# A change to a kernel

A Trainium2 kernel in Tile. Each change is traced through the code before it is run; then its result is given, and at the end why.

## The inputs

From the reference program:

~~~python
D_MODEL = 1024
BATCH = 1
SEQ = 512
DEPTH = 2
N_MIXERS = 2
N_REC_LAYERS = (DEPTH + 1) // 2
N_ATT_LAYERS = DEPTH // 2
EPS = 1e-6
D_RNN = D_MODEL
RG_BLOCKS = 4
RG_BW = D_RNN // RG_BLOCKS
CONV_W = 4
RG_C = 8.0
H_ATT = 16
D_QK = 64
D_V = 64
D_LAT = 128
H_IDX = 8
D_IDX = 64
TOPK_MAX = 256
Q_BLOCK = 128
ATT_SCALE = D_QK ** -0.5
IDX_W_SCALE = (H_IDX ** -0.5) * (D_IDX ** -0.5)
ATT_IN_SPLITS = [H_ATT * D_QK,
                 H_ATT * D_QK + D_LAT,
                 H_ATT * D_QK + D_LAT + H_IDX * D_IDX,
                 H_ATT * D_QK + D_LAT + H_IDX * D_IDX + D_IDX]
ATT_IN_DIM = ATT_IN_SPLITS[-1] + H_IDX
NUM_BUCKETS = 32
MAX_DISTANCE = 128
MAX_EXACT = NUM_BUCKETS // 2
D_FF = 4 * D_MODEL
kernel_name = "hybrid_rglru_dsa_sqrelu_trunk"
_drawn_inputs = setup_inputs
def setup_inputs(seed: int = 0) -> dict:
    key = jax.random.key(seed)
    ks = jax.random.split(key, 24)
    nr, na, L = N_REC_LAYERS, N_ATT_LAYERS, DEPTH
    f32 = jnp.float32
    def nrm(k, shape, scale):
        return jax.random.normal(k, shape, f32) * scale
    u = jax.random.uniform(ks[10], (nr, D_RNN), f32, 0.9, 0.999)
    return {
        "x": jax.random.normal(ks[0], (BATCH, SEQ, D_MODEL), f32),
        "norm_mix_g": 1.0 + nrm(ks[1], (L, D_MODEL), 0.02),
        "norm_mlp_g": 1.0 + nrm(ks[2], (L, D_MODEL), 0.02),
        "final_norm_g": 1.0 + nrm(ks[3], (D_MODEL,), 0.02),
        "rec_w_in": nrm(ks[4], (nr, D_MODEL, 2 * D_RNN), D_MODEL ** -0.5),
        "rec_conv_w": nrm(ks[5], (nr, CONV_W, D_RNN), CONV_W ** -0.5),
        "rec_conv_b": nrm(ks[6], (nr, D_RNN), 0.01),
        "rec_w_a": nrm(ks[7], (nr, RG_BLOCKS, RG_BW, RG_BW), RG_BW ** -0.5),
        "rec_b_a": nrm(ks[8], (nr, D_RNN), 0.01),
        "rec_w_x": nrm(ks[9], (nr, RG_BLOCKS, RG_BW, RG_BW), RG_BW ** -0.5),
        "rec_b_x": nrm(ks[11], (nr, D_RNN), 0.01),
        "rec_lambda": jnp.log(u) - jnp.log1p(-u),
        "rec_w_out": nrm(ks[12], (nr, D_RNN, D_MODEL), D_RNN ** -0.5),
        "att_w_in": nrm(ks[13], (na, D_MODEL, ATT_IN_DIM), D_MODEL ** -0.5),
        "att_kv_norm_g": 1.0 + nrm(ks[14], (na, D_LAT), 0.02),
        "att_w_uk": nrm(ks[15], (na, H_ATT, D_QK, D_LAT), D_LAT ** -0.5),
        "att_w_uv": nrm(ks[16], (na, H_ATT, D_LAT, D_V), D_LAT ** -0.5),
        "att_w_o": nrm(ks[17], (na, H_ATT * D_V, D_MODEL), (H_ATT * D_V) ** -0.5),
        "rel_bias": nrm(ks[18], (NUM_BUCKETS, H_ATT), 0.2),
        "mlp_w_up": nrm(ks[19], (L, D_MODEL, D_FF), D_MODEL ** -0.5),
        "mlp_w_down": nrm(ks[20], (L, D_FF, D_MODEL), D_FF ** -0.5),
    }
def setup_inputs(seed=0):
    import zlib
    import numpy as np
    out = dict(_drawn_inputs(seed))
    spreads = {}
    factors = {'norm_mix_g': 3.211,
     'final_norm_g': 2.981,
     'rec_conv_b': 2.992,
     'rec_b_a': 8.0,
     'rec_b_x': 8.0,
     'att_kv_norm_g': 8.0,
     'rel_bias': 3.512}
    for name, (base, spread) in spreads.items():
        noise = np.random.default_rng([zlib.crc32(name.encode()), seed]).standard_normal(out[name].shape)
        drawn = base * np.exp(spread * noise) if base else spread * noise
        out[name] = __import__('jax').numpy.asarray(drawn.astype(out[name].dtype))
    for name, factor in factors.items():
        out[name] = (out[name] * factor).astype(out[name].dtype)
    return out
~~~

## The kernel

This version passes the check below. Parts that the changes do not touch are left out, as marked.

~~~python
import math
from contextlib import ExitStack
import numpy as np
import concourse.bass as bass
import concourse.tile as tile
from concourse import mybir
from concourse.masks import make_identity
from concourse._compat import with_exitstack
F32 = mybir.dt.float32
F32R = mybir.dt.float32r
BF16 = mybir.dt.bfloat16
AF = mybir.ActivationFunctionType
ALU = mybir.AluOpType
P = 128
S = 512
D = 1024
KT = D // P
FF = 4096
NFF = FF // P
CH = 16
NH = 16
NPAIR = NH // 2
H_IDX = 8
D_IDX = 64
EPS = 1e-6
IDX_SCALE = (H_IDX ** -0.5) * (D_IDX ** -0.5)
NEG = -1.0e38
NEG_SCORE = -3.0e38
TOPK = 128
WR = 3
WH = 4
NB = 70
NWARM = 10
LO_POOL = set(range(11)) - set(range(3)) | {11, 13, 14, 15, 19, 24, 25, 97, 98, 99, 101} | set(range(103, 117))
SCORE_POOL = {(1, 4), (1, 5), (1, 6), (2, 6), (2, 7)}
V_DVE = {(0, 1), (0, 2)}
ATT_HEAD = ("q q M q F p1 p1 q L3 q L1 L2 p1 q p2 p2 L0 p2 p1 k0 k1 p2 p1 p1 q A1 A0 v00 v01 p1 v02 n0 k2 n1 v03 q "
            "p2 p1 p1000")
ATT_LOOP = "KAa0Bk1b2xyzeGnfgm"
V_ITER = 6
WO_ITER = 4
BL = 2
TL = 2
VL = 1
PRM = {}
_off = 0
for _n, _w in (("g_mix0", 8), ("g_mlp0", 8), ("g_mix1", 8), ("g_mlp1", 8), ("g_fin", 8),
               ("conv_w", 32), ("conv_b", 8), ("b_a", 8), ("b_x", 8), ("lam", 8), ("kvg", 1)):
    PRM[_n] = (_off, _w)
    _off += _w
NPRM = _off
A_KIWI, A_QI, A_C, A_Q = 0, 1, 5, 6
def lin_units(w, kts, mts, lead=2):
    kts = list(kts)
    mts = list(mts)
    units = []
    ng = len(kts) // 8
    if lead:
        grp = mts[:lead]
        for g in range(ng - 1):
            for m in grp:
                units.append((w, [(k, m) for k in kts[g * 8:g * 8 + 8]]))
        last = kts[(ng - 1) * 8:]
        blocks = [(k, m) for m in grp for k in last[:6]]
        blocks += [(k, m) for k in last[6:] for m in grp]
        for i in range(lead):
            units.append((w, blocks[i * 8:i * 8 + 8]))
    for m in mts[lead:]:
        for g in range(ng):
            units.append((w, [(k, m) for k in kts[g * 8:g * 8 + 8]]))
    return units
def build_plan():
    plan = {}
    seq = []
    def add(name, units):
        plan[name] = (len(seq), units)
        seq.extend(units)
    add("xr0", [("w_in", [(k, m) for k in (2 * i, 2 * i + 1) for m in range(8, 12)]) for i in range(4)])
    add("xr1", lin_units("w_in", range(8), [12, 13], 0))
    add("g0", [("gates", [(0, j) for j in range(8)])])
    add("xr2", lin_units("w_in", range(8), [14], 0))
    add("g1", [("gates", [(1, j) for j in range(8)])])
    add("xr3", lin_units("w_in", range(8), [15], 0))
    add("g2", [("gates", [(2, j) for j in range(8)])])
    add("ga0", lin_units("w_in", range(8), [0], 0))
    add("g3", [("gates", [(3, j) for j in range(8)])])
    add("ga1", lin_units("w_in", range(8), range(1, 8), 0))
    add("w_out", lin_units("w_out", range(8), range(8), 3))
    for l in range(2):
        if l == 1:
            add("a_idx", lin_units("w_att", range(8), range(0, 5)))
            add("a_c", lin_units("w_att", range(8), [A_C], 0))
            add("uk", [("uk", [(0, j) for j in range(g * 8, g * 8 + 8)]) for g in range(2)])
            add("a_q", lin_units("w_att", range(8), range(A_Q, A_Q + 8), 0))
            add("uv", [("uv", [(0, j) for j in range(8)])])
            add("w_o", lin_units("w_o", range(8), range(8), 3))
        for c in range(2):
            add(f"up{l}{c}", lin_units(f"up{l}", range(8), range(c * CH, c * CH + CH), 2 if c == 0 else 0))
            add(f"dn{l}{c}", lin_units(f"dn{l}", range(c * CH, c * CH + CH), range(8), 2))
    return plan, seq
PLAN, SEQ = build_plan()
NU = len(SEQ)
@with_exitstack
def tile_trunk(ctx: ExitStack, tc: tile.TileContext, xT, wu, prm, bias, out):
    nc = tc.nc
    cpool = ctx.enter_context(tc.tile_pool(name="cpool", bufs=1))
    big = ctx.enter_context(tc.tile_pool(name="big", bufs=NB))
    wraw = ctx.enter_context(tc.tile_pool(name="wraw", bufs=WR))
    whl = ctx.enter_context(tc.tile_pool(name="whl", bufs=WH))
    small = ctx.enter_context(tc.tile_pool(name="small", bufs=4))
    psum = ctx.enter_context(tc.tile_pool(name="psum", bufs=8, space=bass.MemoryType.PSUM))
    cnt = [0]
    def bt(dt, name):
        cnt[0] += 1
        return big.tile([P, S], dt, tag="b", name=f"{name}_{cnt[0]}")
    def pt(name):
        cnt[0] += 1
        return psum.tile([P, S], F32, tag="ps", name=f"{name}_{cnt[0]}")
    def st(w, name):
        cnt[0] += 1
        return small.tile([P, w], F32, tag=f"s{w}", name=f"{name}_{cnt[0]}")
    warm = bt(BF16, "warm")
    nc.vector.memset(warm, 0.0)
    wps = pt("warm")
    for _ in range(NWARM):
        nc.tensor.matmul(wps, lhsT=warm[:, :P], rhs=warm, start=True, stop=True)
    x = [cpool.tile([P, S], F32, name=f"x{k}") for k in range(KT)]
    prm_sb = cpool.tile([P, NPRM], F32, name="prm_sb")
    nc.scalar.dma_start(prm_sb, prm)
    pre_raw = {}
    def pc(name, j):
        o = PRM[name][0] + j
        return prm_sb[:, o:o + 1]
    ident = cpool.tile([P, P], F32, name="ident")
    make_identity(nc, ident)
    ones = cpool.tile([P, P], F32, name="ones")
    nc.gpsimd.memset(ones, 1.0)
    ones_r = cpool.tile([P, P], F32R, name="ones_r")
    nc.vector.tensor_copy(ones_r, ones)
    inv_d = cpool.tile([P, 2], F32, name="inv_d")
    nc.gpsimd.memset(inv_d[:, 0:1], 1.0 / D)
    nc.gpsimd.memset(inv_d[:, 1:2], 1.0 / P)
    identb = cpool.tile([P, P], BF16, name="identb")
    nc.vector.tensor_copy(identb, ident)
    prepped = {}
    state = {"next": 0}
    def lo_engine(u):
        return nc.gpsimd if u in LO_POOL else nc.vector
    UK0 = PLAN["uk"][0]
    def load_raw(u):
        raw = wraw.tile([P, 1024], F32, tag="raw", name=f"raw_{u}")
        if u == 0:
            nc.sync.dma_start(raw[:, :S], wu[u][:, :S])
            nc.sync.dma_start(x[0], xT[:, 0])
            nc.sync.dma_start(raw[:, S:], wu[u][:, S:])
        else:
            nc.sync.dma_start(raw, wu[u])
        return raw
    def prep(u):
        raw = pre_raw.pop(u) if u in pre_raw else load_raw(u)
        if UK0 <= u < UK0 + 2:
            h = []
            l = []
            for j in range(2):
                hh = bt(F32R, "ukh")
                nc.scalar.copy(hh, raw[:, j * S:(j + 1) * S])
                ll = bt(F32R, "ukl")
                nc.gpsimd.tensor_sub(ll, raw[:, j * S:(j + 1) * S], hh)
                h.append(hh)
                l.append(ll)
            prepped[u] = (h, l)
            return
        wh = whl.tile([P, 1024], F32R, tag="wh", name=f"wh_{u}")
        wl = whl.tile([P, 1024], F32R, tag="wl", name=f"wl_{u}")
        for c in ((slice(0, S), slice(S, 2 * S)) if u == 0 else (slice(0, 2 * S),)):
            nc.scalar.copy(wh[:, c], raw[:, c])
            lo_engine(u).tensor_sub(wl[:, c], raw[:, c], wh[:, c])
        prepped[u] = (wh, wl)
    def prep_to(n):
        while state["next"] < min(n, NU):
            prep(state["next"])
            state["next"] += 1
        for u in range(state["next"], min(n + RA, NU)):
            if u not in pre_raw:
                pre_raw[u] = load_raw(u)
    LA = WH - 1
    RA = 1
    WO0 = PLAN["w_o"][0]
    def unit(u):
        n = u + 1 + LA
        if u < WO0:
            n = min(n, WO0)
        prep_to(n)
        return prepped.pop(u)
    def mm3(ps, wh, wl, xh, xl, first, last):
        nc.tensor.matmul(ps, lhsT=wh, rhs=xh, start=first, stop=False)
        nc.tensor.matmul(ps, lhsT=wh, rhs=xl, start=False, stop=False)
        nc.tensor.matmul(ps, lhsT=wl, rhs=xh, start=False, stop=last)
    class Phase:
        def __init__(self, name, xh, xl, k0=0):
            self.u, self.units = PLAN[name]
            self.xh, self.xl, self.k0 = xh, xl, k0
            self.i = 0
            self.total = {}
            for _, blocks in self.units:
                for _, m in blocks:
                    self.total[m] = self.total.get(m, 0) + 1
            self.seen = {}
            self.acc = {}
        def step(self):
            wh, wl = unit(self.u + self.i)
            done = []
            for b, (k, m) in enumerate(self.units[self.i][1]):
                if m not in self.acc:
                    self.acc[m] = pt("mm")
                    self.seen[m] = 0
                c = slice(b * P, (b + 1) * P)
                self.seen[m] += 1
                mm3(self.acc[m], wh[:, c], wl[:, c], self.xh[k - self.k0], self.xl[k - self.k0],
                    self.seen[m] == 1, self.seen[m] == self.total[m])
                if self.seen[m] == self.total[m]:
                    done.append((m, self.acc.pop(m)))
            self.i += 1
            return done
        def run(self, evac, hooks=None):
            for i in range(len(self.units)):
                for m, ps in self.step():
                    evac(m, ps)
                for fn in (hooks or {}).get(i, ()):
                    fn()
    def split(src, name, lo=None):
        h = bt(F32R, name + "h")
        nc.vector.tensor_copy(h, src)
        l = bt(F32R, name + "l")
        (lo or nc.vector).tensor_sub(l, src, h)
        return h, l
    class Norm:
        def __init__(self, g):
            self.g = g
            self.xh = [None] * KT
            self.xl = [None] * KT
            self.acc = None
        def feed(self, k):
            self.feed_split(k)
            self.feed_sq(k)
        def feed_split(self, k):
            if self.g is not None:
                h = bt(F32R, "xh")
                nc.scalar.activation(h, x[k], AF.Identity, scale=pc(self.g, k))
                l = bt(F32R, "xl")
                nc.vector.scalar_tensor_tensor(out=l, in0=x[k], scalar=pc(self.g, k), in1=h,
                                               op0=ALU.mult, op1=ALU.subtract)
                self.xh[k] = h
                self.xl[k] = l
        def feed_sq(self, k):
            sq = bt(F32, "sq")
            nc.scalar.square(sq, x[k])
            if self.acc is None:
                self.acc = sq
            else:
                nc.gpsimd.tensor_add(self.acc, self.acc, sq)
        def mean(self):
            return tok_mean([self.acc], 0)
    def tok_mean(accs, col, ts=range(4)):
        ps = pt("st")
        for t in ts:
            for i, acc in enumerate(accs):
                nc.tensor.matmul(ps[:, t:t + 1], lhsT=acc[:, t * P:(t + 1) * P],
                                 rhs=inv_d[:, col:col + 1], start=(i == 0), stop=(i == len(accs) - 1))
        return ps
    def rsqrt_tok(m, w=4):
        s = st(w, "sq")
        nc.scalar.sqrt(s, m)
        y = st(w, "y")
        nc.vector.reciprocal(y, s)
        t = st(w, "t")
        nc.vector.tensor_mul(t, y, y)
        nc.vector.scalar_tensor_tensor(out=t, in0=t, scalar=-0.5, in1=m, op0=ALU.mult, op1=ALU.mult)
        nc.vector.scalar_tensor_tensor(out=y, in0=t, scalar=1.5, in1=y, op0=ALU.add, op1=ALU.mult)
        return y
    def diag(y, act=False):
        yh = small.tile([P, 4], F32R, tag="yh", name=f"yh_{cnt[0]}", bufs=1)
        nc.vector.tensor_copy(yh, y)
        dl = st(4, "dl")
        nc.vector.tensor_sub(dl, y, yh)
        idb = ident.unsqueeze(1).to_broadcast([P, 4, P])
        res = []
        for v in (y, dl):
            dg = bt(F32R, "dg")
            if act:
                for t in range(4):
                    nc.scalar.activation(dg[:, t * P:(t + 1) * P], ident, AF.Identity, scale=v[:, t:t + 1])
                res.append(dg)
                continue
            nc.vector.tensor_tensor(out=dg.rearrange("p (t q) -> p t q", t=4), in0=idb,
                                    in1=v.unsqueeze(2).to_broadcast([P, 4, P]), op=ALU.mult)
            res.append(dg)
        return res
    def bcast(dg, name):
        ps = pt("bc")
        nc.tensor.matmul(ps, lhsT=ones_r, rhs=dg[0], start=True, stop=False)
        nc.tensor.matmul(ps, lhsT=ones_r, rhs=dg[1], start=False, stop=True)
        b = bt(F32, name)
        nc.scalar.copy(b, ps)
        return b
    def mean_eps(ps):
        m = st(4, "me")
        nc.vector.tensor_scalar(out=m, in0=ps[:, 0:4], scalar1=EPS, scalar2=None, op0=ALU.add)
        return m
    nrm = Norm("g_mix0")
    nc.scalar.square(ones[:, 0:1], ones[:, 0:1])
    pre_raw[0] = load_raw(0)
    nc.sync.dma_start(x[1], xT[:, 1])
    pre_raw[1] = load_raw(1)
    for k in (2, 3, 4):
        nc.sync.dma_start(x[k], xT[:, k])
    pre_raw[2] = load_raw(2)
    for k in (5, 6, 7):
        nc.sync.dma_start(x[k], xT[:, k])
    prep(0)
    state["next"] = 1
    sqa = []
    for k in range(KT):
        nrm.feed_split(k)
        if k in (2, 4):
            prep(k // 2)
            state["next"] = k // 2 + 1
        sq = bt(F32, "sq")
        nc.scalar.square(sq, x[k])
        if k < 2:
            sqa.append(sq)
        else:
            (nc.gpsimd if k < 7 else nc.vector).tensor_add(sqa[k % 2], sqa[k % 2], sq)
    def softplus_lam():
        lam = prm_sb[:, PRM["lam"][0]:PRM["lam"][0] + 8]
        nl = st(8, "nl")
        nc.vector.tensor_scalar(out=nl, in0=lam, scalar1=-1.0, scalar2=None, op0=ALU.mult)
        ab = st(8, "ab")
        nc.vector.tensor_max(ab, nl, lam)
        e = st(8, "e")
        nc.scalar.activation(e, ab, AF.Exp, scale=-1.0)
        den = st(8, "den")
        nc.vector.tensor_scalar(out=den, in0=e, scalar1=2.0, scalar2=None, op0=ALU.add)
        rden = small.tile([P, 8], F32, tag="rden", name="rden")
        nc.vector.reciprocal(rden, den)
        sv = small.tile([P, 8], F32, tag="sv", name="sv")
        nc.vector.tensor_mul(sv, e, rden)
        s2 = small.tile([P, 8], F32, tag="s2", name="s2")
        nc.vector.tensor_mul(s2, sv, sv)
        qv = small.tile([P, 8], F32, tag="qv", name="qv")
        nc.vector.tensor_scalar(out=qv, in0=s2, scalar1=1.0 / 17.0, scalar2=None, op0=ALU.mult)
        for n in (15, 13, 11, 9, 7, 5, 3):
            nc.vector.scalar_tensor_tensor(out=qv, in0=qv, scalar=1.0 / n, in1=s2, op0=ALU.add, op1=ALU.mult)
        nc.vector.scalar_tensor_tensor(out=qv, in0=qv, scalar=1.0, in1=sv, op0=ALU.add, op1=ALU.mult)
        mx = small.tile([P, 8], F32, tag="mx", name="mx")
        nc.vector.tensor_scalar(out=mx, in0=nl, scalar1=0.0, scalar2=None, op0=ALU.max)
        c8 = cpool.tile([P, 8], F32, name="c8")
        nc.vector.scalar_tensor_tensor(out=c8, in0=qv, scalar=2.0, in1=mx, op0=ALU.mult, op1=ALU.add)
        nc.vector.tensor_scalar(out=c8, in0=c8, scalar1=8.0, scalar2=None, op0=ALU.mult)
        c8n = cpool.tile([P, 8], F32, name="c8n")
        nc.vector.tensor_scalar(out=c8n, in0=c8, scalar1=-1.0, scalar2=None, op0=ALU.mult)
        return c8, c8n
    xc = {}
    xch = [None] * KT
    xcl = [None] * KT
    hs = [None] * KT
    yh = [None] * KT
    yl = [None] * KT
    rbx = {}
    def ev_xr(*items):
        ms = [mt - 8 for mt, _ in items]
        xr = {}
        for mt, ps in items:
            r = bt(F32, "xr")
            nc.vector.tensor_mul(r, ps, rbx["r"])
            xr[mt - 8] = r
        for m in ms:
            c = bt(F32, "xc")
            nc.scalar.activation(c, xr[m], AF.Identity, scale=pc("conv_w", 24 + m), bias=pc("conv_b", m))
            xc[m] = c
        for j in (1, 2, 3):
            for m in ms:
                nc.vector.scalar_tensor_tensor(out=xc[m][:, j:], in0=xr[m][:, :S - j],
                                               scalar=pc("conv_w", (3 - j) * 8 + m), in1=xc[m][:, j:],
                                               op0=ALU.mult, op1=ALU.add)
        for m in ms:
            xch[m], xcl[m] = split(xc[m], "xc")
    blk = {}
    def gates_mm(n):
        u0, _ = PLAN[f"g{n}"]
        wh, wl = unit(u0)
        prs = []
        for j in range(2):
            for mi in range(2):
                ps = pt("gt")
                for ki in range(2):
                    b = j * 4 + mi * 2 + ki
                    c = slice(b * P, (b + 1) * P)
                    mm3(ps, wh[:, c], wl[:, c], xch[2 * n + ki], xcl[2 * n + ki], ki == 0, ki == 1)
                prs.append(ps)
        blk[n] = {"ps": prs}
    def gates_sig(n):
        prs = blk[n]["ps"]
        rr = []
        ii = []
        for mi in range(2):
            r = bt(F32, "r")
            nc.scalar.activation(r, prs[mi], AF.Sigmoid, bias=pc("b_a", 2 * n + mi))
            rr.append(r)
        for mi in range(2):
            i = bt(F32, "i")
            nc.scalar.activation(i, prs[2 + mi], AF.Sigmoid, bias=pc("b_x", 2 * n + mi))
            nc.gpsimd.tensor_mul(i, i, xc[2 * n + mi])
            ii.append(i)
        blk[n] = {"r": rr, "i": ii}
    def gates_exp(n):
        aa = []
        for mi in range(2):
            m = 2 * n + mi
            r = blk[n]["r"][mi]
            a = bt(F32, "a")
            nc.scalar.activation(a, r, AF.Exp, scale=c8n[:, m:m + 1])
            th = bt(F32, "th")
            nc.scalar.activation(th, r, AF.Tanh, scale=c8[:, m:m + 1])
            a2 = bt(F32, "a2")
            nc.scalar.square(a2, a)
            aa.append((a, th, a2))
        blk[n]["a"] = aa
    def gates_s2(n):
        for a, th, a2 in blk[n]["a"]:
            nc.vector.scalar_tensor_tensor(out=th, in0=a2, scalar=1.0, in1=th, op0=ALU.add, op1=ALU.mult)
    def gates_s3(n):
        for mi in range(2):
            nc.scalar.sqrt(blk[n]["a"][mi][1], blk[n]["a"][mi][1])
    def gates_s4(n):
        for mi in range(2):
            m = 2 * n + mi
            a, th, _ = blk[n]["a"][mi]
            nc.vector.tensor_mul(th, th, blk[n]["i"][mi])
            h = bt(F32, "hs")
            nc.vector.tensor_tensor_scan(out=h, data0=a, data1=th, initial=0.0, op0=ALU.mult, op1=ALU.add)
            hs[m] = h
        blk.pop(n)
    GC = math.sqrt(2.0 / math.pi)
    gz = {}
    def ev_ga1(m, ps):
        eng = nc.vector if m == KT - 1 else nc.gpsimd
        g = bt(F32, "g")
        nc.vector.tensor_mul(g, ps, rbx["r"])
        z = bt(F32, "z")
        nc.scalar.square(z, g)
        eng.tensor_scalar(out=z, in0=z, scalar1=0.044715, scalar2=1.0, op0=ALU.mult, op1=ALU.add)
        eng.tensor_mul(z, z, g)
        gz[m] = (g, z)
    def ev_ga2(m, ps):
        z = gz[m][1]
        nc.scalar.activation(z, z, AF.Tanh, scale=GC)
    def ga_y1(m):
        g, z = gz[m]
        nc.vector.scalar_tensor_tensor(out=z, in0=z, scalar=1.0, in1=g, op0=ALU.add, op1=ALU.mult)
    def ga_y2(m):
        g, z = gz.pop(m)
        nc.vector.scalar_tensor_tensor(out=z, in0=z, scalar=0.5, in1=hs[m], op0=ALU.mult, op1=ALU.mult)
        yh[m], yl[m] = split(z, "y")
    def evs(d, fn):
        for m, ps in d:
            fn(m, ps)
    ph = Phase("xr0", nrm.xh, nrm.xl)
    ph.step()
    ph.step()
    ph.step()
    nc.vector.tensor_add(sqa[0], sqa[0], sqa[1])
    dg = diag(rsqrt_tok(mean_eps(tok_mean(sqa[:1], 0))))
    c8, c8n = softplus_lam()
    da = ph.step()
    rbx["r"] = bcast(dg, "rB")
    ph = Phase("xr1", nrm.xh, nrm.xl)
    d4 = ph.step()
    ev_xr(*da[:2])
    d5 = ph.step()
    ev_xr(*da[2:])
    gates_mm(0)
    gates_sig(0)
    d6 = Phase("xr2", nrm.xh, nrm.xl).step()
    ev_xr(*d4, *d5)
    gates_mm(1)
    gates_sig(1)
    gates_exp(0)
    d7 = Phase("xr3", nrm.xh, nrm.xl).step()
    gates_s2(0)
    gates_exp(1)
    gates_mm(2)
    ev_xr(*d6, *d7)
    gates_s2(1)
    gates_s3(0)
    gates_s3(1)
    gates_sig(2)
    d0 = Phase("ga0", nrm.xh, nrm.xl).step()
    gates_s4(0)
    gates_s4(1)
    gates_mm(3)
    evs(d0, ev_ga1)
    gates_sig(3)
    evs(d0, ev_ga2)
    gates_exp(2)
    ph = Phase("ga1", nrm.xh, nrm.xl)
    d1 = ph.step()
    gates_s2(2)
    gates_exp(3)
    ga_y1(0)
    evs(d1, ev_ga1)
    evs(d1, ev_ga2)
    gates_s2(3)
    ga_y2(0)
    d2 = ph.step()
    gates_s3(2)
    gates_s3(3)
    ga_y1(1)
    evs(d2, ev_ga1)
    evs(d2, ev_ga2)
    gates_s4(2)
    ga_y2(1)
    gates_s4(3)
    for m in range(3, 8):
        d = ph.step()
        ga_y1(m - 1)
        evs(d, ev_ga1)
        ga_y2(m - 1)
        evs(d, ev_ga2)
    ga_y1(7)
    ga_y2(7)
    def residual(nx):
        def ev(m, ps):
            nc.vector.tensor_add(x[m], x[m], ps)
            nx.feed(m)
        return ev
    nx = Norm("g_mlp0")
    Phase("w_out", yh, yl).run(residual(nx))
    def mlp(l, nin, nout):
        r2 = []
        hh = []
        hl = []
        def ev_up(m, ps):
            t = bt(F32, "t")
            nc.scalar.activation(t, ps, AF.Relu)
            h = bt(F32R, "hh")
            nc.scalar.square(h, t)
            nc.gpsimd.tensor_mul(t, t, t)
            lo = bt(F32R, "hl")
            nc.vector.tensor_sub(lo, t, h)
            hh.append(h)
            hl.append(lo)
        def mk_dn(c):
            def ev_dn(m, ps):
                t = bt(F32, "t")
                nc.vector.tensor_mul(t, ps, r2[0])
                nc.vector.tensor_add(x[m], x[m], t)
                if c == 1:
                    nout.feed(m)
            return ev_dn
        box = {}
        def st0():
            h = bt(F32R, "ah")
            nc.scalar.copy(h, nin.acc)
            lo = bt(F32R, "al")
            nc.vector.tensor_sub(lo, nin.acc, h)
            box["a"] = (h, lo)
        def st1():
            ps = pt("bc")
            nc.tensor.matmul(ps, lhsT=ones_r, rhs=box["a"][0], start=True, stop=False)
            nc.tensor.matmul(ps, lhsT=ones_r, rhs=box["a"][1], start=False, stop=True)
            r = bt(F32, "r2B")
            nc.vector.tensor_scalar(out=r, in0=ps, scalar1=1.0 / D, scalar2=EPS, op0=ALU.mult, op1=ALU.add)
            nc.vector.reciprocal(r, r)
            r2.append(r)
        for c in range(2):
            hh.clear()
            hl.clear()
            Phase(f"up{l}{c}", nin.xh, nin.xl).run(ev_up, {2: [st0], 4: [st1]} if c == 0 else None)
            ph = Phase(f"dn{l}{c}", list(hh), list(hl), c * CH)
            if l == 0 or c == 0:
                ph.run(mk_dn(c))
        if l == 1:
            return ph, mk_dn(1), r2[0]
    nx2 = Norm("g_mix1")
    mlp(0, nx, nx2)
    rq = small.tile([P, 4], F32, tag="rq", name="rq")
    rq2 = small.tile([P, 4], F32, tag="rq2", name="rq2")
    ab = {}
    def att_st0():
        m = mean_eps(nx2.mean())
        y = rsqrt_tok(m)
        nc.vector.reciprocal(rq2, m)
        nc.vector.tensor_copy(rq, y)
        ab["d"] = diag(y)
    def att_st1():
        ab["r"] = bcast(ab["d"], "rB1")
        ab["r8"] = bt(F32, "rB8")
        nc.scalar.mul(ab["r8"], ab["r"], 0.125)
    kih = bt(F32R, "kih")
    kil = bt(F32R, "kil")
    wt = cpool.tile([P, 4, 8], F32, name="wt")
    score = {}
    for t in (1, 2, 3):
        score[t] = bt(F32, "score")
        w = (t + 1) * P
        nc.gpsimd.memset(score[t][:, :w], 0.0)
        nc.gpsimd.affine_select(out=score[t][:, t * P:w], in_=score[t][:, t * P:w],
                                compare_op=ALU.is_ge, fill=NEG_SCORE, base=0,
                                pattern=[[-1, P]], channel_multiplier=1)
    mask = {t: cpool.tile([P, (t + 1) * P], BF16, name=f"mask{t}") for t in (1, 2, 3)}
    def idx_head(h, q):
        for t in (1, 2, 3):
            w = (t + 1) * P
            ps = pt("ix")
            lt = q[:, t * P:(t + 1) * P]
            nc.tensor.matmul(ps[:, :w], lhsT=lt, rhs=kih[:, :w], start=True, stop=False)
            nc.tensor.matmul(ps[:, :w], lhsT=lt, rhs=kil[:, :w], start=False, stop=True)
            rl = bt(F32, "rl")
            nc.scalar.activation(rl[:, :w], ps[:, :w], AF.Relu)
            if (t, h) in SCORE_POOL:
                nc.gpsimd.tensor_scalar(out=rl[:, :w], in0=rl[:, :w], scalar1=wt[:, t, h:h + 1], scalar2=1.0,
                                        op0=ALU.mult, op1=ALU.mult)
                nc.gpsimd.tensor_add(score[t][:, :w], score[t][:, :w], rl[:, :w])
            else:
                nc.vector.scalar_tensor_tensor(out=score[t][:, :w], in0=rl[:, :w], scalar=wt[:, t, h:h + 1],
                                               in1=score[t][:, :w], op0=ALU.mult, op1=ALU.add)
    def stack(src, qa, qb, lo):
        nc.scalar.copy(qa[0:64], src[0:64])
        nc.scalar.copy(qb[64:128], src[64:128])
        lo.tensor_sub(qa[64:128], src[0:64], qa[0:64])
        lo.tensor_sub(qb[0:64], src[64:128], qb[64:128])
    qi = {}
    def ev_idx(m, ps):
        if m == A_KIWI:
            ab["kiwi"] = ps
        else:
            qa = bt(F32R, "qia")
            qb = bt(F32R, "qib")
            stack(ps, qa, qb, nc.vector)
            qi[2 * (m - A_QI)] = qa
            qi[2 * (m - A_QI) + 1] = qb
    def ev_kiwi():
            ps = ab["kiwi"]
            rB = ab["r"]
            kf = bt(F32, "kf")
            nc.vector.tensor_mul(kf[0:64], ps[0:64], rB[0:64])
            nc.scalar.copy(kih[0:64], kf[0:64])
            nc.scalar.copy(kih[64:128], kf[0:64])
            nc.vector.tensor_sub(kil[0:64], kf[0:64], kih[0:64])
            nc.vector.tensor_sub(kil[64:128], kf[0:64], kih[0:64])
            raw = bt(F32, "kiwi")
            nc.scalar.copy(raw, ps)
            kw["raw"] = raw
    kw = {}
    def kiwi_w():
            raw = kw["raw"]
            pw = pt("pw")
            for t in range(4):
                nc.tensor.transpose(pw[:, t * P:(t + 1) * P], raw[:, t * P:(t + 1) * P], ident)
            for t in range(4):
                nc.vector.tensor_scalar(out=wt[:, t, :], in0=pw[:, t * P + 64:t * P + 72],
                                        scalar1=rq2[:, t:t + 1], scalar2=IDX_SCALE,
                                        op0=ALU.mult, op1=ALU.mult)
    wk = {}
    def topk_round(grp):
        m8 = {}
        src = {}
        for t in grp:
            w = (t + 1) * P
            m8[t] = st(8, "m8")
            src[t] = wk.get(t, score[t])
            nc.vector.max(out=m8[t], in_=src[t][:, :w])
# ... lines 674 to 679 left out
    def topk_mask(t):
        w = (t + 1) * P
        nc.vector.tensor_tensor(out=wk[t][:, :w], in0=wk[t][:, :w], in1=score[t][:, :w], op=ALU.is_equal)
        nc.scalar.mul(mask[t][:, :w], wk[t][:, :w], NEG)
    def topk_steps():
        for i in range(TOPK // 8):
            topk_round((1, 3 - i % 2))
            yield
        topk_mask(1)
        for _ in range(TOPK // 16):
            topk_round((2, 3))
            yield
        topk_mask(2)
        topk_mask(3)
        yield
    tk = topk_steps()
    def pump(n):
        for _ in range(n):
            next(tk, None)
    cc = []
    cb = {}
    def ev_c(ps):
        sq = bt(F32, "csq")
        nc.scalar.square(sq, ps)
        cb["sq"] = sq
        cb["raw"] = bt(F32, "craw")
        nc.scalar.activation(cb["raw"], ps, AF.Identity, scale=pc("kvg", 0))
    def c_mean():
        pm = tok_mean([cb["sq"]], 1)
        v = st(4, "cv")
        nc.vector.tensor_mul(v, pm[:, 0:4], rq2)
        nc.vector.tensor_scalar(out=v, in0=v, scalar1=EPS, scalar2=None, op0=ALU.add)
        cb["y"] = rsqrt_tok(v)
        nc.vector.tensor_mul(cb["y"], cb["y"], rq)
        cb["d"] = diag(cb["y"], True)
    def c_fin():
        sB = bcast(cb["d"], "sB")
        cf = bt(F32, "cf")
        nc.gpsimd.tensor_mul(cf, cb["raw"], sB)
        h = bt(F32R, "ch")
        nc.scalar.copy(h, cf)
        l = bt(F32R, "cl")
        nc.gpsimd.tensor_sub(l, cf, h)
        cc.extend((h, l))
    def idx2(j):
        for h in (2 * j, 2 * j + 1):
            idx_head(h, qi.pop(h))
    Phase("a_idx", nx2.xh, nx2.xl).run(ev_idx, {
        0: [att_st0],
        1: [att_st1, ev_kiwi],
# ... lines 730 to 733 left out
    pump(2)
    for m, ps in Phase("a_c", nx2.xh, nx2.xl).step():
        ev_c(ps)
    pump(4)
# ... lines 738 to 744 left out
    def ev_q(m, ps):
        qf = bt(F32, "qf")
        if qs:
            nc.vector.tensor_mul(qf, ps, ab["r8"])
        else:
            nc.scalar.copy(qf, ps)
            nc.gpsimd.tensor_mul(qf, qf, ab["r8"])
        qa = bt(F32R, "qa")
        qb = bt(F32R, "qb")
        stack(qf, qa, qb, nc.gpsimd)
        qs.append((qa, qb))
    vh = {}
    vl = {}
    vw = []
    def v_group(j, t):
        if not vw:
            vw.extend(unit(PLAN["uv"][0]))
        wh, wl = vw
        ps = pt("v")
        tc_ = slice(t * P, (t + 1) * P)
        jc = slice(j * S, (j + 1) * S)
        nc.tensor.matmul(ps, lhsT=cc[0][:, tc_], rhs=wh[:, jc], start=True, stop=False)
        nc.tensor.matmul(ps, lhsT=cc[1][:, tc_], rhs=wh[:, jc], start=False, stop=False)
        nc.tensor.matmul(ps, lhsT=cc[0][:, tc_], rhs=wl[:, jc], start=False, stop=True)
        vf = bt(F32, "vf")
        nc.scalar.copy(vf, ps)
        vh[t, j] = bt(F32R, "vh")
        nc.scalar.copy(vh[t, j], vf)
        vl[t, j] = bt(F32R, "vl")
        (nc.vector if (j, t) in V_DVE else nc.gpsimd).tensor_sub(vl[t, j], vf, vh[t, j])
    ph = Phase("a_q", nx2.xh, nx2.xl)
    kst = {}
    bts = {}
    def load_bias(h):
        b = bt(F32, "bias")
        nc.sync.dma_start(b, bias[:, h])
        nc.gpsimd.affine_select(out=b[:, 3 * P:], in_=b[:, 3 * P:], compare_op=ALU.is_ge, fill=NEG, base=0,
                                pattern=[[-1, P]], channel_multiplier=1)
        bts[h] = b
    kps = {}
    def k_head(h):
        c = slice((h % 4) * P, (h % 4) * P + P)
        ps = pt("k")
        mm3(ps, ukh[h // 4][:, c], ukl[h // 4][:, c], cc[0], cc[1], True, True)
        kps[h] = ps
    def k_ev(h):
        ps = kps.pop(h)
        kh = bt(F32R, "kh")
        nc.scalar.copy(kh, ps)
        kl = bt(F32R, "kl")
        nc.vector.tensor_sub(kl, ps, kh)
        kst[h] = (kh, kl)
    probs = {}
    stat = {}
    def qk(h, part):
# ... lines 800 to 802 left out
        if part == 0:
            sx = small.tile([P, 12], F32, tag="s12", name=f"stat_{h}", bufs=6)
            stat[h] = (sx[:, 0:4], sx[:, 4:8], sx[:, 8:12])
            base = pt("qk")
            sp = bt(F32, "pa")
            probs[h] = {0: sp[:, 0:P], 1: sp[:, P:3 * P]}
        else:
            kst.pop(h)
            bts.pop(h)
        rs, nm, _ = stat[h]
        todo = []
        for t in ((0, 1) if part == 0 else (2, 3)):
            w = (t + 1) * P
            n = max(256, w)
            pst = base[:, t * 256:t * 256 + n] if t < 2 else pt("qk")[:, :n]
            lt = q[:, t * P:(t + 1) * P]
            nc.tensor.matmul(pst, lhsT=lt, rhs=kh[:, :n], start=True, stop=False)
            nc.tensor.matmul(pst, lhsT=lt, rhs=kl[:, :n], start=False, stop=(t == 0))
            if t:
                nc.tensor.matmul(pst, lhsT=identb, rhs=mask[t][:, :n], start=False, stop=True)
            if part:
                probs[h][t] = bt(F32, "pb")[:, :w]
            todo.append((t, w, pst))
        todos[h, part] = (todo, b)
    todos = {}
    def qk_t(h, part):
        rs, nm, _ = stat[h]
        todo, b = todos[h, part]
        for t, w, pst in todo:
            bs = b[:, (3 - t) * P:(3 - t) * P + w]
            nc.vector.tensor_tensor_reduce(out=probs[h][t], in0=pst[:, :w], in1=bs, scale=-1.0, scalar=3.0e38,
                                           op0=ALU.add, op1=ALU.min, accum_out=nm[:, t:t + 1])
    def qk_e(h, part):
        rs, nm, _ = stat[h]
        todo, _ = todos.pop((h, part))
        for t, w, pst in todo:
            nc.scalar.activation(probs[h][t], probs[h][t], AF.Exp, bias=nm[:, t:t + 1], scale=-1.0,
                                 accum_out=rs[:, t:t + 1])
    def norm_p(h, part):
        rs, _, ri = stat[h]
        c = slice(2 * part, 2 * part + 2)
        nc.vector.reciprocal(ri[:, c], rs[:, c])
        for t in ((0, 1) if part == 0 else (2, 3)):
            nc.gpsimd.tensor_scalar(out=probs[h][t], in0=probs[h][t], scalar1=ri[:, t:t + 1], scalar2=1.0,
                                    op0=ALU.mult, op1=ALU.mult)
    pts = {}
    LAY = (((0, 0), (1, 0), (2, 0), (3, 0)),
# ... lines 850 to 852 left out
    def tr(h, i):
        lay = LAY[i]
        ps = pt("tr")
        z = (4 - len(lay)) * P
        for j, (t, s) in enumerate(lay):
            nc.tensor.transpose(ps[:, z + j * P:z + (j + 1) * P], probs[h][t][:, s * P:(s + 1) * P], ident)
        tps[h, i] = ps
    def tr_ev(h, i):
        ps = tps.pop((h, i))
        z = (4 - len(LAY[i])) * P
        th = bt(F32R, "pth")
        tl = bt(F32R, "ptl")
        if i == 1:
            nc.gpsimd.memset(th.bitcast(F32)[:, :z], 0.0)
            nc.gpsimd.memset(tl.bitcast(F32)[:, :z], 0.0)
        nc.scalar.copy(th[:, z:], ps[:, z:])
        nc.vector.tensor_sub(tl[:, z:], ps[:, z:], th[:, z:])
        pts.setdefault(h, []).append((th, tl))
    os_ = []
    def pv_head(h):
        p0, p1, p2 = pts.pop(h)
        j = h // 8
        c = slice((h // 2 % 4) * P, (h // 2 % 4) * P + P)
        ps = pt("o")
        items = ((0, p0, 0, 0), (1, p2, 128, 128), (3, p1, 0, 256), (2, p1, 256, 256))
        for i, (s, pp, mo, o) in enumerate(items):
            for n in range(3):
                nc.tensor.matmul(ps[:, o:], lhsT=(vl if n == 2 else vh)[s, j][:, c], rhs=pp[n % 2][:, mo:mo + S - o],
                                 start=(i == 0 and n == 0), stop=(i == 3 and n == 2))
        ops[h] = ps
    ops = {}
    def pv_ev(h):
        ps = ops.pop(h)
        if h % 2 == 0:
            os_.append((bt(F32R, "oh"), bt(F32R, "ol")))
        oh, ol = os_[h // 2]
        r = slice((h % 2) * 64, (h % 2) * 64 + 64)
        nc.scalar.copy(oh[r], ps[r])
        nc.vector.tensor_sub(ol[r], ps[r], oh[r])
    def q_step():
        for m, ps in ph.step():
            ev_q(m, ps)
    def k_full(h):
        k_head(h)
        k_ev(h)
    def a_full(h):
        qk(h, 0)
        qk_t(h, 0)
        qk_e(h, 0)
# ... lines 902 to 920 left out
    ACTS = {
# ... lines 922 to 947 left out
        def __init__(self):
            self.acc = None
# ... lines 950 to 963 left out
    ph, ev, r2 = mlp(1, nx3, nf)
    for _ in range(len(ph.units) - 2):
        for m, ps in ph.step():
# ... lines 967 to 971 left out
    HS = S // 2
    for half in range(2):
        hc = slice(half * HS, (half + 1) * HS)
        ps = pt("mm")[:, :HS]
        n = 0
        for (wh, wl), blocks in last:
# ... lines 978 to 993 left out
        def out_tr(k):
            for t in ts:
                nc.tensor.transpose(tb[t, k // 4][:, (k % 4) * P:(k % 4 + 1) * P], gx[k][:, t * P:(t + 1) * P], ident)
# ... lines 997 to 1012 left out
def _t5_bucket(n):
    n = max(int(n), 0)
    if n < 16:
        return n
    v = np.log(np.float32(n) / np.float32(16)) / np.float32(math.log(128 / 16)) * np.float32(16)
    return min(16 + int(v), 31)
# ... lines 1019 to 1054 left out
    def put(name, a):
        o, w = PRM[name]
        prm[:, o:o + w] = a
    def cols(v):
        return v.reshape(-1, P).T
# ... lines 1060 to 1075 left out
def kernel(**inputs):
# ... lines 1077 to 1081 left out
    for name in ("xT", "wu", "prm", "bias"):
        a = np.ascontiguousarray(packed[name])
        arrays[f"in_{name}_dram"] = a
        args.append(nc.dram_tensor(f"in_{name}_dram", a.shape, mybir.dt.from_np(a.dtype), kind="ExternalInput").ap())
    args.append(nc.dram_tensor("out_0_dram", (S, D), F32, kind="ExternalOutput").ap())
# ... lines 1087 to 1092 left out
~~~

## The check

Each version is built for the chip and then run in the instruction-level simulator with its race detector on. The run must end, and the outputs must be finite and agree with the reference within bounds. A version can fail by a data race, a semaphore race, a deadlock, NaN or inf, wrong values, a read of memory that it has not written, or a refusal by the build. The simulator fills memory that was never written with NaN and refuses most reads of bytes that still belong to an earlier tile. Tile gives a tile its slot at its first write; tiles of one tag take their slots in the order in which the code first writes them, while other ready work may be reordered; a deadlock over slots is found when the kernel is built.

## Change 1, to the kernel above

~~~diff
--- before.py
+++ after.py
@@ -27,9 +27,9 @@
 NEG = -1.0e38
 NEG_SCORE = -3.0e38
 TOPK = 128
-WR = 3
+WR = 7
 WH = 4
-NB = 70
+NB = 69
 NWARM = 10
 LO_POOL = set(range(11)) - set(range(3)) | {11, 13, 14, 15, 19, 24, 25, 97, 98, 99, 101} | set(range(103, 117))
 SCORE_POOL = {(1, 4), (1, 5), (1, 6), (2, 6), (2, 7)}
@@ -142,6 +142,9 @@
     nc.gpsimd.memset(inv_d[:, 1:2], 1.0 / P)
     identb = cpool.tile([P, P], BF16, name="identb")
     nc.vector.tensor_copy(identb, ident)
+    tm = cpool.tile([P, 1], mybir.dt.int32, name="tmask")
+    nc.vector.memset(tm, -4096)
+    tmask = tm.bitcast(F32)
     prepped = {}
     state = {"next": 0}
     def lo_engine(u):
@@ -170,12 +173,11 @@
                 l.append(ll)
             prepped[u] = (h, l)
             return
-        wh = whl.tile([P, 1024], F32R, tag="wh", name=f"wh_{u}")
         wl = whl.tile([P, 1024], F32R, tag="wl", name=f"wl_{u}")
         for c in ((slice(0, S), slice(S, 2 * S)) if u == 0 else (slice(0, 2 * S),)):
-            nc.scalar.copy(wh[:, c], raw[:, c])
-            lo_engine(u).tensor_sub(wl[:, c], raw[:, c], wh[:, c])
-        prepped[u] = (wh, wl)
+            nc.vector.scalar_tensor_tensor(out=wl[:, c], in0=raw[:, c], scalar=tmask, in1=raw[:, c],
+                                           op0=ALU.bitwise_and, op1=ALU.subtract, reverse1=True)
+        prepped[u] = (raw.bitcast(F32R), wl)
     def prep_to(n):
         while state["next"] < min(n, NU):
             prep(state["next"])
~~~

### Trace

1. The diff, in its order.
   - `WR = 3` becomes `WR = 7` (pool `wraw`, tag `raw`, [128, 1024] F32, 4096 bytes per partition). `NB = 70` becomes `NB = 69` (pool `big`, tag `b`, 2048 bytes).
   - `tm` is a new [128, 1] int32 tile in `cpool`, filled with -4096 by VectorE. `tmask` is its F32 view.
   - In `prep`, tile `wh` (tag `wh`, 4096 bytes, 4 slots) is gone.
   - The ScalarE copy and the `lo_engine(u)` subtract become one VectorE `scalar_tensor_tensor` with `bitwise_and`, `subtract` and `reverse1=True`. `prepped[u]` now holds `raw.bitcast(F32R)` and `wl`.

2. Space. `wraw` grows from 3 × 4096 = 12288 to 7 × 4096 = 28672 bytes, which is +16384. Removing tag `wh` with `WH = 4` gives -16384. `NB` gives -2048. `tm` adds 4 bytes before padding, so any padding under 2048 bytes still leaves the net at or below zero.

3. Do seven `raw` slots suffice, now that a raw tile lives until its matmuls end? `unit(u)` calls `prep_to(u + 4)`, so units u to u+3 are prepped, and `RA = 1` loads raw u+4. At u = 0, raws 0 to 4 occupy five slots. At u = 1, raw 5 makes six counting raw 0. At u = 2, raw 6 makes seven. At u = 3, raw 7 takes the slot of raw 0, whose matmuls were traced in the first step. In the middle, raw u+4 waits for raw u-3, whose readers all lie earlier. No cycle forms there.

4. Long holds. `v_group` keeps `vw` from `unit(PLAN["uv"][0])` over many iterations. For `u < WO0` the limit is `n = min(n, WO0)`, and `uv` is the single unit before `w_o`, so nothing past it is prepped under that limit. Only raw `WO0` is loaded ahead under that limit. Under that limit, once `a_q` is done, the held set is the `uv` raw and one preload. Once `w_o` starts, at most five more live raws are needed beside a possibly still busy `uv` raw, which makes six of seven. The final half loops read `for (wh, wl), blocks in last`. The printed `range(len(ph.units) - 2)` leaves two units, so two raws and two `wl` tiles are held, with `WH = 4`.

5. Tag `wl` keeps four slots. At `unit(u)`, `wl_{u+3}` takes the slot of `wl_{u-1}`, whose matmuls were traced before. That closes as the old `wh` did, one for one.

6. Unit 0 is loaded in halves through `raw[:, :S]` and `raw[:, S:]`. The new loop keeps the slices `(0, S)` and `(S, 2S)`, so each half's VectorE op follows its own DMA. The matmul reads `raw` directly, a fresh read of DMA-written bytes. Tile orders it after the DMA through the same tile's history if the bitcast view keeps that tile. `th.bitcast(F32)` in `tr_ev` already relies on such a view.

7. The `uk` units. The branch `if UK0 <= u < UK0 + 2` returns before the change and still builds `ukh` and `ukl` by copy and subtract. Those raws are released after their four readers.

8. `NB = 69`. Could one slot fewer in `big` close a cycle? No `big` tile was removed or added. The peak depends on many live tiles in attention, and parts of that schedule (`ACTS`, lines 902 to 947) are left out, so the margin cannot be formed. It stays a small risk.

9. `tm`. The value -4096 is exact in fp32, so the int32 store is 0xFFFFF000. It is written on VectorE before `prep(0)` is traced, and the reader is on VectorE too. The Trainium skill, on VectorE's DRAIN, warns that a same-engine read after write needs a semaphore. Tile supplies it when the bitcast view keeps the tile.

10. The arithmetic intended: `reverse1` gives in1 minus (in0 & mask), that is raw minus truncated raw. This is finite and exact for normal values, with 23 - 12 = 11 mantissa bits kept in the truncated part. Under this reading `wl` is the right remainder only if the matmul sees `raw` truncated at those 12 bits. If it used full fp32, `wl·xh` would count the remainder twice, a relative error up to about 2^-11. If it rounded to nearest, elements rounded upwards would be off by one unit of the kept bits. The Trainium skill does not say how TensorE treats unrounded float32r bytes.

11. Is the instruction legal? It mixes a bitwise op0 with an arithmetic op1, on fp32 operands, with an F32 pointer scalar that has a NaN bit pattern. The Trainium skill's page on DVE scalar operands and raw-bit mode describes bit-vector mode as a state of the instruction: stream converters and scalars pass raw bits, and an ALU `ADD` may then act on them. For fp32 streams the conversion is the identity, so the datapath could compute this. One flag covers the whole instruction, however, while the two ops belong to different classes. Nothing printed uses a bitwise op, on fp32 or otherwise, so no line closes the question of a builder check on the mix or on the dtypes.

12. Is the matmul operand legal? Every float32r operand printed so far gets its nonzero data from an instruction whose output dtype is F32R: `nc.vector.tensor_copy(ones_r, ones)` even for exact ones, `nc.scalar.copy(wh...)`, and `split`. The only F32-view writes are the zero memsets in `tr_ev`. After the change, `raw` is F32, filled by `nc.sync.dma_start(raw, wu[u])`, and reaches TensorE through a bare bitcast. No instruction rounds it. A builder that wants float32r inputs to have a rounding producer would object at the first `mm3` of `xr0`. The copy for `ones_r`, numerically needless, hints at such a rule but does not prove it.

13. Neighbours. ScalarE and GpSimd lose work and VectorE gains it. The two tensor inputs are the same AP, so they start in the same quadrant, as does `tmask` at partition 0. The quadrant hang of VectorE therefore does not arise. `wl` is a separate tile, so no overlap of input and output exists.

14. Weighing. Slots, space and ordering close: the riskiest held access, `raw` under matmuls, is covered by seven slots against six needed. What remains open is legality, in two places (steps 11 and 12), both met at build before any value exists. Next is value semantics (step 10), where truncation by the matmul would make the mask exact. Then comes the slot margin of `NB = 69`. The mask of 12 bits and the traded slots fit a consistent design, so a pass is quite possible. The most likely first failure is a refusal at the build, over the mixed bitwise and arithmetic instruction or the unrounded float32r operand.

Verdict before the run: the build refuses it (chance of passing: 42 in 100).

### Result

The version was refused by the build.

~~~text
AssertionError: scalar_tensor_tensor: op0=bitwise_and and op1=subtract pair a bitwise op with an arithmetic op; both must be bitwise or both arithmetic (bypass pairs with either)
  line 1090, in kernel: tile_trunk(tc, *args)
  line 322, in tile_trunk: prep(0)
  line 178, in prep: nc.vector.scalar_tensor_tensor(out=wl[:, c], in0=raw[:, c], scalar=tmask, in1=raw[:, c],
~~~

## Why change 1 failed

Another version passed the same check. Against the failing version (the hunks that bear on the fault; 7 others are left out):

~~~diff
--- before.py
+++ after.py
@@ -142,9 +143,6 @@
     nc.gpsimd.memset(inv_d[:, 1:2], 1.0 / P)
     identb = cpool.tile([P, P], BF16, name="identb")
     nc.vector.tensor_copy(identb, ident)
-    tm = cpool.tile([P, 1], mybir.dt.int32, name="tmask")
-    nc.vector.memset(tm, -4096)
-    tmask = tm.bitcast(F32)
     prepped = {}
     state = {"next": 0}
     def lo_engine(u):
@@ -173,11 +171,12 @@
                 l.append(ll)
             prepped[u] = (h, l)
             return
+        wh = whl.tile([P, 1024], F32R, tag="wh", name=f"wh_{u}")
         wl = whl.tile([P, 1024], F32R, tag="wl", name=f"wl_{u}")
         for c in ((slice(0, S), slice(S, 2 * S)) if u == 0 else (slice(0, 2 * S),)):
-            nc.vector.scalar_tensor_tensor(out=wl[:, c], in0=raw[:, c], scalar=tmask, in1=raw[:, c],
-                                           op0=ALU.bitwise_and, op1=ALU.subtract, reverse1=True)
-        prepped[u] = (raw.bitcast(F32R), wl)
+            nc.scalar.copy(wh[:, c], raw[:, c])
+            lo_engine(u).tensor_sub(wl[:, c], raw[:, c], wh[:, c])
+        prepped[u] = (wh, wl)
     def prep_to(n):
         while state["next"] < min(n, NU):
             prep(state["next"])
~~~

The build stops at the first converted unit. The traceback ends in `prep(0)`, at the new `nc.vector.scalar_tensor_tensor(out=wl[:, c], in0=raw[:, c], scalar=tmask, in1=raw[:, c], ...)`. It passes `op0=ALU.bitwise_and` and `op1=ALU.subtract`.

The deciding rule comes from the message: the two ops must be both bitwise or both arithmetic, and only bypass pairs with either. The intent was to AND each word with 0xFFFFF000 and subtract the result from raw in one instruction. The first half wants raw bits and the second an fp32 subtract. The Trainium skill's page on DVE scalar operands and raw-bit mode describes bit-vector mode as passing streams and scalars as raw bits. That fits the rule but does not state a ban on the pairing.

The call does not depend on data, on `WR` or on `NB`. The first slice of unit 0 is enough.

The passing version has no masking instruction. `nc.scalar.copy(wh[:, c], raw[:, c])` writes an F32R high part, and `lo_engine(u).tensor_sub(wl[:, c], raw[:, c], wh[:, c])` is a plain arithmetic op. `tm` and `tmask` are gone too. This cures the fault, because the offending pair no longer exists. It also returns the ScalarE copy and the `wh` tiles that the change meant to save.

On a chip. The build refuses this version, so no program exists and nothing reaches a chip.

The trace in hindsight. The forecast was right. Step 11 decided it: it singled out the instruction that "mixes a bitwise op0 with an arithmetic op1" and noted that one mode flag covers both ops. It could not cite the rule, and step 14 left the cause shared with the unrounded float32r operand.

Recounted: 7 × 4096 - 3 × 4096 = 16384 equals the removed 4 × 4096, and raws 0 to 6 fill seven slots by u = 2.

The result settles only the op pair. The bitcast `raw` under TensorE (step 12), the rounding question (step 10) and the slot margin of `NB = 69` (step 8) were not run. Step 8 rested partly on left-out lines, and step 12 on a guess about the builder. The passing version no longer has the bare bitcast, and the hunks shown do not give its `NB`.

To carry over. When a change fuses a bit mask and a subtraction into one `scalar_tensor_tensor`, check that op0 and op1 are both bitwise or both arithmetic before weighing slots or values; the build refuses a mixed pair.
